# A change to a kernel

A Trainium2 kernel in raw Bass. Each change is traced through the code before it is run; then its result is given, and at the end why.

## The inputs

From the reference program:

~~~python
D_MODEL = 1024
BATCH = 1
SEQ = 256
DEPTH = 2
CTX_LEN = 256
GRID_W = 64
HEAD_DIM = 64
BRANCH_WIDTH = 512
N_BRANCH = 3
CONV_WIDTH = BRANCH_WIDTH
CONV_K = 3
NA_HEADS = BRANCH_WIDTH // HEAD_DIM
NA_WIDTH = NA_HEADS * HEAD_DIM
NA_ROWS_MAX = 8
NA_COLS = 16
NA_QCOL_BLOCK = 16
NA_KCOL_BLOCK = 32
SW_Q_HEADS = BRANCH_WIDTH // HEAD_DIM
SW_KV_HEADS = 2
SW_Q_WIDTH = SW_Q_HEADS * HEAD_DIM
SW_KV_WIDTH = SW_KV_HEADS * HEAD_DIM
SW_WINDOW = 128
SW_BLOCK = 128
ROPE_BASE = 10000.0
ROPE_AXIS_FREQS = HEAD_DIM // 4
N_EXPERTS = 16
EXPERT_FF = 1024
CAPACITY_FACTOR = 2
RMS_EPS = 1e-6
NEG = -1e30
IN_SPLITS = [CONV_WIDTH] * 3 + [NA_WIDTH] * 3 + [SW_Q_WIDTH, SW_KV_WIDTH, SW_KV_WIDTH] + [D_MODEL] * N_BRANCH
IN_WIDTH = 3 * CONV_WIDTH + 3 * NA_WIDTH + SW_Q_WIDTH + 2 * SW_KV_WIDTH + N_BRANCH * D_MODEL
kernel_name = 'hybrid_dit_conv_natten_swa_ec_moe'
_drawn_inputs = setup_inputs
def setup_inputs(seed: int = 0) -> dict:
    key = jax.random.key(seed)
    ks = jax.random.split(key, 19)
    D = D_MODEL
    def nrm(k, shape, scale):
        return jax.random.normal(k, shape, jnp.float32) * scale
    return {
        'x': nrm(ks[0], (BATCH, SEQ, D), 1.0),
        'c': nrm(ks[1], (BATCH, D), 1.0),
        'ctx': nrm(ks[2], (BATCH, CTX_LEN, D), 1.0),
        'c_ctx': nrm(ks[3], (D,), 1.0),
        'w_ada': nrm(ks[4], (DEPTH, D, 6 * D), 0.5 * D ** -0.5),
        'b_ada': nrm(ks[5], (DEPTH, 6 * D), 0.02),
        'g_mix': 1.0 + nrm(ks[6], (DEPTH, D), 0.02),
        'w_in': nrm(ks[7], (DEPTH, D, IN_WIDTH), D ** -0.5),
        'conv_w': nrm(ks[8], (DEPTH, CONV_K, CONV_WIDTH), CONV_K ** -0.5),
        'na_rpb': nrm(ks[9], (DEPTH, NA_HEADS, 2 * NA_ROWS_MAX - 1, 2 * NA_COLS - 1), 0.1),
        'sw_sink': nrm(ks[10], (DEPTH, SW_Q_HEADS), 0.5),
        'w_branch': nrm(ks[11], (DEPTH, N_BRANCH, BRANCH_WIDTH, D), BRANCH_WIDTH ** -0.5),
        'w_out': nrm(ks[12], (DEPTH, D, D), D ** -0.5),
        'g_ffn': 1.0 + nrm(ks[13], (DEPTH, D), 0.02),
        'w_router': nrm(ks[14], (DEPTH, D, N_EXPERTS), D ** -0.5),
        'w_exp_gate': nrm(ks[15], (DEPTH, N_EXPERTS, D, EXPERT_FF), D ** -0.5),
        'w_exp_up': nrm(ks[16], (DEPTH, N_EXPERTS, D, EXPERT_FF), D ** -0.5),
        'w_exp_down': nrm(ks[17], (DEPTH, N_EXPERTS, EXPERT_FF, D), EXPERT_FF ** -0.5),
        'g_final': 1.0 + nrm(ks[18], (D,), 0.02),
    }
def setup_inputs(seed=0):
    import zlib
    import numpy as np
    out = dict(_drawn_inputs(seed))
    spreads = {}
    factors = {'g_mix': 4.159, 'na_rpb': 45.019, 'sw_sink': 8.0, 'g_ffn': 5.275, 'g_final': 8.302}
    for name, (base, spread) in spreads.items():
        noise = np.random.default_rng([zlib.crc32(name.encode()), seed]).standard_normal(out[name].shape)
        drawn = base * np.exp(spread * noise) if base else spread * noise
        out[name] = __import__('jax').numpy.asarray(drawn.astype(out[name].dtype))
    for name, factor in factors.items():
        out[name] = (out[name] * factor).astype(out[name].dtype)
    return out
~~~

## The kernel

This version passes the check below. Parts that the changes do not touch are left out, as marked.

~~~python
from contextlib import ExitStack
import numpy as np
import concourse.bass as bass
from concourse import mybir
D = 1024
SEQ = 256
CTX = 256
TOK = SEQ + CTX
DEPTH = 2
GRID_W = 64
HD = 64
BW = 512
# ... lines 13 to 15 left out
KD = D // 128
KB = BW // 128
NTT = TOK // 128
# ... lines 19 to 22 left out
SLOT = 4096
NSLOT = 8
# ... lines 25 to 27 left out
ORDER = [[2, 3, 6, 7, 4, 5, 0, 1], [3, 6, 7, 4, 5, 0, 1, 2]]
NCH = 6 * NE
NBLK = 3
COL = dict(ab=0, ac=512, ax=1024, nq=1536, nk=2048, nv=2560, sq=3072, sk=3584, sv=3712, gate=3840)
SH1, SC1, GT1, SH2, SC2, GT2V = range(6)
def shape_constants():
# ... lines 34 to 47 left out
    swmask = np.where(np.abs(q - t[None, None, :]) <= 128, 0.0, NEG).astype(np.float32)
    c = p[:, None] % GRID_W
    kc = t[None, :] % GRID_W
    start = np.clip(c - 8, 0, GRID_W - 16)
    namask = np.where((kc >= start) & (kc < start + 16), 0.0, NEG).astype(np.float32)
    sel = np.zeros((128, 2, 128), np.float32)
    for s in range(2):
        sel[s::32, s, :] = 1.0
    slots = np.tile(np.arange(1, CAP + 1, dtype=np.float32), (128, 1))
    flat = [ident, rope.reshape(128, -1), rot, swmask.reshape(128, -1), namask, sel.reshape(128, -1), slots]
# ... lines 58 to 64 stand in the diff
                 nk=None, ns=None, ntt=None, o_ready=None, o_ready_need=None, ord=None, out=None, out_tile=None, p=None,
                 parts=None, pt_before=None, qt=None, ready=None, recent=None, ref=None, rope=None, rot_tile=None, s=None,
                 set=None, sets=None, slot=None, split_end=None, src=None, sum=None, tile=None, tiles=None, u=None, unit=None,
                 units=None, used_tile=None, v=None, v_ready=None, which=None, width=None, x_updated=None):
        self.ac_tile = ac_tile
        self.act = act
        self.arrive = arrive
        self.arrived = arrived
        self.at = at
# ... lines 74 to 79 stand in the diff
        self.br = br
        self.c_tile = c_tile
        self.chunk = chunk
        self.code = code
        self.col = col
        self.d = d
        self.d_tile = d_tile
        self.dve = dve
        self.end = end
        self.expert = expert
# ... lines 90 to 95 left out
        self.hts = hts
# ... lines 97 to 99 left out
        self.kind = kind
        self.kk = kk
        self.l = l
        self.layer = layer
# ... lines 104 to 108 left out
        self.mods = mods
# ... lines 110 to 113 left out
        self.ntt = ntt
# ... lines 115 to 133 left out
        self.src = src
# ... lines 135 to 143 left out
        self.which = which
        self.width = width
        self.x_updated = x_updated
class Plan:
    def __init__(self):
        self.steps = [[] for _ in range(DEPTH + 1)]
        self.layer = 0
        self.tiles = self.turn = self.act = self.dve = 0
        self.recent = [None] * NBLK
        self.blocks = []
        self.chunks = []
        self.arrive = [0] * NWIN
        self.top = 0
        self.occupants = []
        self.units = self.sets = self.biases = 0
        self.mods = 0
        self.bias_unit = [None] * 4
        self.ropes = 0
        self.obs = 0
        self.sums = 0
        self.turns = 0
        self.gt_free = None
        self.pt_before = [None, None]
        self.deferred = []
        self.scored = self.turned = None
    def add(self, kind, **kw):
        s = Step(kind=kind, layer=self.layer, **kw)
        self.steps[self.layer].append(s)
        return s
    def tile(self, act=False, dve=False, bank=None):
        n = self.tiles
        self.tiles += 1
        own = bank is None
        if own:
            bank = self.turn % NBLK
            self.turn += 1
        t = Step(n=n, bank=bank, before=self.recent[bank] if own else None, ready=n + 1, act=None, dve=None)
        if act:
            self.act += 1
            t.act = self.act
        if dve:
            self.dve += 1
            t.dve = self.dve
        if own:
            self.recent[bank] = t
        return t
    def load(self, parts, place=None, free=None):
        size = sum(shape[0] * shape[1] for _, shape, _ in parts)
        if place is None:
            if self.top + size > STREAM[self.layer] * SLOT:
                self.top = 0
            lo, hi = self.top, self.top + size
            self.top = hi
        else:
            lo, hi = place, place + size
        i = len(self.chunks) % NWIN
        self.arrive[i] += 16 * len(parts)
        before = [free] if free else [c for a, b, c in self.occupants if a < hi and lo < b]
        if len(self.chunks) >= NWIN:
            before.append(self.chunks[-NWIN])
        self.occupants = [o for o in self.occupants if not (lo <= o[0] and o[1] <= hi)]
        c = Step(n=i, at=lo, arrived=self.arrive[i], before=before, parts=parts, split_end=None, used_tile=None)
        self.occupants.append((lo, hi, c))
        self.chunks.append(c)
        self.add("load", chunk=c)
        return c
    def block(self, chunk, at, width, col, kk, n, src, out, tile, **kw):
        b = Step(b=len(self.blocks), chunk=chunk, at=at, width=width, col=col, kk=kk, n=n, src=src, tile=tile, out=out, **kw)
        self.blocks.append(b)
        chunk.split_end = b.b + 1
        return b
    def flush(self):
        todo, self.deferred = self.deferred, []
        for f in todo:
            f()
def ksteps(P, b):
    return [("k", b, k) for k in range(b.kk)]
WAHEAD = 2
NWS = WAHEAD + 1
def make_plan():
    P = Plan()
    def finish_block(b):
# ... lines 226 to 234 left out
        elif b.out in ("sk", "sq"):
            def rope():
# ... lines 237 to 240 left out
                P.add("finish", blk=b)
            P.deferred.append(rope)
    def emit(atom):
        kind = atom[0]
        if kind == "k":
            P.add("k", blk=atom[1], k=atom[2])
        elif kind == "done":
            finish_block(atom[1])
        elif kind == "call":
            atom[1]()
        else:
            raise ValueError(kind)
    def run(atoms):
        for a in atoms:
            emit(a)
    def ada(l, c, loaded=None):
        def go():
            halves = loaded or [P.load([(0, (4, 512), ("w_ada", l, 512 * c, 512, 4 * r, 4))]) for r in range(2)]
            v, half = c // 2, c % 2
            mm = P.tile(dve=True)
            for ch in halves:
                ch.used_tile = mm.ready
            s = P.add("ada", l=l, v=v, half=half, chunk=halves, tile=mm)
            def turn():
                if v == GT2V:
                    s.out = [P.tile(dve=True) for _ in range(2)]
                else:
                    s.out = [P.tile(dve=True) for _ in range(2 if v == SC2 else 1)]
                    P.mods += len(s.out)
                P.add("ada2", l=l, v=v, half=half, out=s.out, tile=mm)
            P.deferred.append(turn)
        return go
    def window_load(l, c):
        return l, c, [P.load([(0, (4, 512), ("w_ada", l, 512 * c, 512, 4 * r, 4))]) for r in range(2)]
    def window_ada(l, c, pieces):
        mm = P.tile(act=True)
        for ch in pieces:
            ch.used_tile = mm.ready
        P.turns += 1
        s = Step(kind="wada", layer=P.layer, l=l, v=c // 2, half=c % 2, chunk=pieces, tile=mm, turned=P.turns)
        if s.v != GT2V:
            P.mods += 1
        return s
    for l in range(DEPTH):
        P.layer = l
        last = l == DEPTH - 1
        NT = SEQ if last else TOK
# ... lines 288 to 305 stand in the diff
                b = P.block(ch[i // 2], 0, 256, 128 * (i % 2), 8, NT, "h", name, t, i=i)
                if name == "ac":
                    ac_tiles[i:] = [t]
                b.ac_tile = ac_tiles[i]
                if name == "ab":
                    P.obs += 1
# ... lines 312 to 317 stand in the diff
                        emit(one)
                        emit(two)
                        P.steps[l] += turns[k + 5:k + 6]
                    turns = []
                    run([("done", head), ("done", b)])
                else:
                    run(ksteps(P, b) + [("done", b)])
        o_conv = P.obs
        ch = col_chunk("nv")
        sv = None
        for i in range(KB + 1):
            if i == KB:
                ch = P.load([(0, (8, 128), ("w_in", l, COL["sv"], 128))])
            b = P.block(ch[i // 2] if i < KB else ch, 0, 256 if i < KB else 128, 128 * (i % 2) if i < KB else 0, 8, TOK, "h", "v", P.tile(act=True), i=i)
            run(ksteps(P, b) + [("done", b)])
            sv = b
        def qk(br, p, l=l, NT=NT):
            info = Step(br=br, p=p)
            atoms = []
            if br == "na":
                ch = P.load([(0, (8, 128), ("w_in", l, COL["nq"] + 128 * p, 128)),
                             (1024, (8, 128), ("w_in", l, COL["nk"] + 128 * p, 128))])
                for j, (name, n) in enumerate((("nq", NT), ("nk", TOK))):
                    t = None
                    b = P.block(ch, 1024 * j, 128, 0, 8, n, "h", name, None, p=p, info=info)
                    atoms += [("call", (lambda b=b: open_tile(b, dict(act=True, dve=True))))] + ksteps(P, b)
# ... lines 344 to 346 left out
                    atoms.append(("call", fin))
            else:
                names = (("sk", TOK),) if p == 0 else ()
                names += (("sq", NT),)
                parts = []
                for j, (name, n) in enumerate(names):
                    c = COL["sk"] if name == "sk" else COL["sq"] + 128 * p
                    parts.append((1024 * j, (8, 128), ("w_in", l, c, 128)))
                ch = P.load(parts)
                for j, (name, n) in enumerate(names):
                    b = P.block(ch, 1024 * j, 128, 0, 8, n, "h", name, None, p=p, info=info)
                    atoms += [("call", (lambda b=b: open_tile(b, dict(act=True))))] + ksteps(P, b)
                    atoms.append(("done", b))
# ... lines 360 to 362 left out
        def dpair(i, d2, l=l, NT=NT):
            gch = P.load([(0, (8, 256), ("w_in", l, COL["gate"] + D * i + 256 * d2, 256))])
            rch = P.load([(0, (4, 256), ("w_branch", l * 3 + i, 256 * d2, 256))])
            atoms = []
            for j in range(2):
                d = 2 * d2 + j
                g = P.block(gch, 0, 256, 128 * j, 8, NT, "h", "gate", None, i=i, d=d)
                atoms += [("call", (lambda b=g: open_tile(b, dict(act=True))))] + ksteps(P, g)
# ... lines 371 to 440 left out
        P.o_need = {0: o_conv}
# ... lines 442 to 480 left out
        P.c_tile = P.tiles
# ... lines 482 to 485 left out
        ch = [P.load([(0, (8, 512), ("w_out", l, 512 * half, 512))]) for half in range(2)]
# ... lines 487 to 497 left out
        else:
            soon = {}
            for d, c in ((3, 0), (5, 1)):
                at_ = SLOT * ORDER[l][2 + c]
# ... lines 502 to 507 left out
        for d in range(8):
            out_tile = P.tile(dve=True) if d else None
            b = P.block(ch[d // 4], 0, 512, 128 * (d % 4), 8, NT, "m", "out", P.tile(act=True), d=d, ord=8 * l + d)
            steps = ksteps(P, b)
            run(steps[:4])
            if d:
                prior.out_tile = out_tile
                P.add("finish", blk=prior)
            run(steps[4:])
            if d == 0:
                P.add("router_weights", mods=P.mods)
            b.mods = P.mods
            run([("done", b)])
# ... lines 521 to 524 left out
            if d == 5:
                P.add("presquare", d=0, ntt=2 * ns, x_updated=halved)
            if d == 6:
                P.add("presquare", d=1, ntt=2 * ns, x_updated=prior.out_tile.dve)
            if d == 4:
                halved = prior.out_tile.dve
            if d in soon:
                soon[d]()
                expert_load(*soon[d, "c"])
                late.append(window_load(l + 1, len(late) + 2))
# ... lines 535 to 538 left out
        P.add("finish", blk=prior)
# ... lines 540 to 542 left out
        lt, at = P.tile(dve=True), P.tile(dve=True, bank=3)
        late = [window_ada(*a) for a in late]
        P.add("route", ns=ns, l=l, early=late, lt=lt, at=at, code=P.tile(dve=True))
        for c in range(len(early), NSLOT):
            j = ORDER[l][c]
            if j < STREAM[l]:
                expert_load(*[o for a, b, o in P.occupants if a < SLOT * (j + 1) and SLOT * j < b and o.expert is None])
            else:
                expert_load(Step(used_tile=dense_end))
        m = P.add("moe", ns=ns, tiles=P.tiles,
                  c_tile=stage_c_end, d_tile=dense_end, recent=list(P.recent), act=P.act, dve=P.dve)
        P.occupants = [(SLOT * j, SLOT * (j + 1), Step(expert=l, slot=ORDER[l].index(j))) for j in range(NSLOT)]
        P.recent = [None] * NBLK
        P.top = 0
    P.layer = DEPTH
    P.add("final")
    P.blocks = [s.blk for l in range(DEPTH) for s in P.steps[l] if s.kind == "k" and s.k == 0]
    for i, b in enumerate(P.blocks):
        b.b = i
        b.chunk.split_end = i + 1
    for l in range(DEPTH):
# ... lines 564 to 579 stand in the diff
    f32 = mybir.dt.float32
    f32r = mybir.dt.float32r
    ALU = mybir.AluOpType
    ACT = mybir.ActivationFunctionType
    AX = mybir.AxisListType
    P = make_plan()
    ctx = ExitStack()
    with ctx:
        slab = ctx.enter_context(nc.sbuf_tensor("slab", [128, SLAB], f32))
        del slab
        base = nc.sbuf_base - SLAB * 4
        cursor = [base]
        def region(nbytes):
            at = cursor[0]
            cursor[0] += nbytes
            assert cursor[0] <= base + SLAB * 4, cursor[0] - base
            return at
        def sb(name, shape, at, dt=f32):
            return nc.alloc_sbuf_tensor_at(name, shape, dt, offset=at)
        R_X = region(16384)
# ... lines 600 to 609 left out
        X = sb("X", [128, NTT, D], R_X)
        ring = sb("ring", [128, NSLOT * SLOT], R_RING)
# ... lines 612 to 614 left out
        for l, (n, o_at) in enumerate(((TOK, R_O), (SEQ, R_O + 16384))):
            OH.append([sb(f"OH{l}{i}", [128, KB, n], o_at + 32 * n * i, f32r) for i in range(2)])
            OL.append([sb(f"OL{l}{i}", [128, KB, n], o_at + 32 * n * i + 16 * n, f32r) for i in range(2)])
# ... lines 618 to 621 left out
        AC = sb("AC", [128, KB, TOK], R_Q + 8192)
        U = sb("U", [128, KB, 2, SEQ + 2], R_Q + 16384)
        MH = [sb(f"MH{l}", [128, KD, n], at_, f32r) for l, (n, at_) in enumerate(((TOK, R_Q), (SEQ, R_Q + 16384)))]
        ML = [sb(f"ML{l}", [128, KD, n], at_, f32r) for l, (n, at_) in enumerate(((TOK, R_Q + 16384), (SEQ, R_Q + 24576)))]
        RPBT = [sb(f"RPBT{l}", [8 * RPB_R, RPB_REP, RPB_C], R_O + 16384 + 8192 * l) for l in range(DEPTH)]
        tiled = [nc.dram_tensor(f"rpb_tiled{l}", (8 * RPB_R, RPB_REP * RPB_C), f32, kind="Internal").ap() for l in range(DEPTH)]
        HH = sb("HH", [128, KD, TOK], R_HT, f32r)
        HL = sb("HL", [128, KD, TOK], R_HT + 16384, f32r)
        WH = [sb(f"WH{i}", [128, KD, 128], R_WS + 8192 * i, f32r) for i in range(NWS)]
        WL = [sb(f"WL{i}", [128, KD, 128], R_WS + 8192 * i + 4096, f32r) for i in range(NWS)]
        MRG = sb("MRG", [128, KD, TOK], R_MRG)
# ... lines 633 to 636 left out
        YT = [sb(f"YT{i}", [128, TOK], R_P + 2048 * i) for i in range(2)]
# ... lines 638 to 641 left out
        VT = [sb(f"VT{i}", [128, TOK], at_) for i, at_ in enumerate((R_GT, R_QT))]
# ... lines 643 to 670 left out
        at = [sum(CONST_W[:i]) for i in range(len(CONST_W) + 1)]
# ... lines 672 to 681 left out
        COLS = sb("COLS", [128, NCOLS], region(4 * NCOLS))
# ... lines 683 to 713 left out
        def sem(name):
            return ctx.enter_context(nc.semaphore(name))
        const_in = sem("const_in")
        x_in = sem("x_in")
        ctx_in = sem("ctx_in")
# ... lines 719 to 736 left out
        ht_ready = sem("ht_ready")
# ... lines 738 to 800 left out
        def source(ref):
            name, i, c0, n = ref[:4]
            a = A[name]
# ... lines 804 to 807 left out
        def place(at_, shape):
            return ring[:, at_:at_ + shape[0] * shape[1]].rearrange("p (k n) -> p k n", k=shape[0])
        def block_weights(b):
            return place(b.chunk.at + b.at, (b.kk, b.width))[:, :, b.col:b.col + 128]
        def wait_released(engine, chunks):
            for o in chunks:
                if o.expert is not None:
# ... lines 815 to 819 left out
        def x_tile(d, ntt):
            return X[:, 0:ntt, 128 * d:128 * d + 128]
# ... lines 822 to 824 left out
        block = ctx.enter_context(nc.Block())
        @block.sync
        def _(sp):
            sp.dma_start(CONST[:], A["consts"]).then_inc(const_in, 16)
            r96 = A["b_ada"].rearrange("l (r p) -> (l r) p", p=128)
            sp.dma_start(ROWS[0:96, 0, :], r96).then_inc(const_in, 16)
            sp.dma_start(ROWS[96:112, 0, :], A["g_mix"].rearrange("l (r p) -> (l r) p", p=128)).then_inc(const_in, 16)
            for l in range(DEPTH):
                sp.dma_start(ROWS3[4 * l:4 * l + 4, :], A["b_ada"][l, SH2 * D:GT2V * D].rearrange("(r n) -> r n", n=512)).then_inc(const_in, 16)
            sp.dma_start(ROWS[112:128, 0, :], A["g_ffn"].rearrange("l (r p) -> (l r) p", p=128)).then_inc(const_in, 16)
            sp.dma_start(ROWS3[8:12, :], A["g_ffn"].rearrange("l (r n) -> (l r) n", n=512)).then_inc(const_in, 16)
            sp.dma_start(ROWS[0:8, 1, :], A["c"].rearrange("o (r p) -> (o r) p", p=128)).then_inc(const_in, 16)
            sp.dma_start(ROWS[8:16, 1, :], A["c_ctx"].rearrange("(r p) -> r p", p=128)).then_inc(const_in, 16)
            sp.dma_start(ROWS[16:NROW2, 1, :], A["conv_w"].rearrange("l t (r p) -> (l t r) p", p=128)).then_inc(const_in, 16)
            def load_expert(l, c):
                e, j, at_ = c // 6, c % 6, SLOT * ORDER[l][c % NSLOT]
                src = A[("w_exp_gate", "w_exp_up", "w_exp_down")[j // 2]][l, e, 512 * (j % 2):512 * (j % 2 + 1), :]
                sp.dma_start(ring[:, at_:at_ + SLOT], src.rearrange("(p k) n -> p (k n)", k=4)).then_inc(expert_in[c % NSLOT], 16)
            for l in range(DEPTH + 1):
# ... lines 844 to 855 stand in the diff
                            sp.dma_start(SINK[:].rearrange("p l h -> p (l h)"),
                                         bcast_rows(A["sw_sink"].rearrange("l h -> (l h)"))).then_inc(late_const_in, 16)
                    elif s.kind == "gt2_bias":
                        sp.wait_ge(pv_ready, s.sets)
                        row = A["b_ada"][s.l, GT2V * D:(GT2V + 1) * D]
                        for q in range(2):
                            sp.dma_start(GT2[:, q, :], bcast_rows(row)).then_inc(gt2_in, 16)
                    elif s.kind == "router_load":
                        sp.wait_ge(blk_ready, s.c_tile)
                        sp.dma_start(WRN[:], A["w_router"][l].rearrange("(k p) e -> p k e", p=128)).then_inc(wrn_in, 16)
                    elif s.kind == "expert_load":
                        wait_released(sp, s.early)
                        load_expert(l, s.d)
                    elif s.kind == "moe":
                        for c in range(NSLOT, NCH):
                            sp.wait_ge(chunk_used, NCH * l + c - NSLOT + 1)
                            load_expert(l, c)
                    elif s.kind == "final":
                        sp.wait_ge(chunk_used, NCH * DEPTH)
                        sp.dma_start(GF[:], bcast_rows(A["g_final"])).then_inc(gf_in, 16)
                        sp.wait_ge(x_added, SCB0[DEPTH] + 2)
                        sp.dma_start(out.rearrange("o (t p) d -> p (o t) d", p=128), XN[:, 0:2, :]).then_inc(out_written, 16)
                        sp.wait_ge(out_written, 16)
        @block.gpsimd
        def _(pool):
            waited_layer = 0
            turned_to = []
            def mask(x):
                if x.bias == 1:
                    pool.wait_ge(const_in, 16 * NCONST)
                pool.wait_ge(bias_in[x.bias % 2], 32 * ((x.bias + 1) // 2 if x.bias % 2 else x.bias // 2))
                nc.gpsimd.tensor_tensor(BIAS[x.at][:], BIAS[x.at][:], NAM, ALU.add).then_inc(bias_ready, 1)
            for l in range(DEPTH):
                pool.dma_start(RPB[:, l, :], A["na_rpb"][l].rearrange("h r c -> (h r) c")).then_inc(rpb_in, 16)
# ... lines 890 to 892 left out
            pool.wait_ge(ht_ready, 1)
# ... lines 894 to 897 left out
            for l in range(DEPTH):
                for s in P.steps[l]:
                    if s.kind == "bias":
# ... lines 901 to 907 left out
                        for rr in range(2):
# ... lines 909 to 912 left out
                            pool.dma_start(BIAS[x.at][64 * rr:64 * rr + 64, :].rearrange("p (r k) -> p r k", r=4),
                                           toeplitz).then_inc(bias_in[x.bias % 2], 16)
# ... lines 915 to 921 left out
                    elif s.kind == "router_weights":
                        if l == 0:
                            pool.wait_ge(late_const_in, 16 * (DEPTH + 1))
                        pool.wait_ge(mod_ready, s.mods)
# ... lines 926 to 963 left out
        def _(act):
# ... lines 965 to 970 left out
            def norm(s):
                nc.scalar.activation(PRIME[:, 15 + norms[0]:16 + norms[0]], SLOTS[:, 0:1], ACT.Sqrt)
                for tt in range(s.ntt):
                    if s.layer > 0:
                        act.wait_ge(x_added, SCB0[s.layer] - SPG[s.layer - 1] + 2 * (tt + 1))
                    elif tt % 2 == 0:
                        act.wait_ge((x_in, ctx_in)[tt // 2], 16)
                    last = nc.scalar.activation(XN[:, tt, :], X[:, tt, :], ACT.Square, accum_out=SS[:, tt:tt + 1])
                last.then_inc(sq_ready, 1)
                root(s)
                if s.kind == "norm":
                    act.wait_ge(rs_ready, norms[0])
                    for c in range(2):
                        for tt in range(s.ntt // 2, s.ntt):
                            last = nc.scalar.activation(XN[:, tt, 512 * c:512 * c + 512], X[:, tt, 512 * c:512 * c + 512], ACT.Copy, scale=RS[:, tt:tt + 1])
                        last.then_inc(xn_act, 1)
            def root(s):
                norms[0] += 1
                act.wait_ge(var_ready, norms[0])
                nc.scalar.activation(SD[:, 0:s.ntt], VV[:, 0:s.ntt], ACT.Sqrt).then_inc(std_ready, 1)
            for l in range(DEPTH + 1):
                for s in P.steps[l]:
                    kind = s.kind
                    if kind == "pre":
                        act.wait_ge(blk_ready, s.tile.ready)
                        link(nc.scalar.copy(COLS[:], BLK[s.tile.bank][:, 0:NCOLS]))
                        nc.scalar.activation(TC, COLS[:, C_COND:C_CONV], ACT.Tanh, scale=0.5).then_inc(act_evicted, 1)
                    elif kind == "split":
                        b = s.blk
                        act.wait_ge(w_in[b.chunk.n], b.chunk.arrived)
# ... lines 1001 to 1003 left out
                        nc.scalar.copy(WH[b.b % NWS][:, 0:b.kk, :], w).then_inc(split_hi, 1)
                    elif kind == "norm":
                        norm(s)
                    elif kind == "presquare":
# ... lines 1008 to 1010 left out
                        for tt in range(s.ntt):
                            if s.d == 0:
                                part, junk = X[:, tt, 0:512], SQA[:]
                            else:
                                part, junk = X[:, tt, 512:768], SQA[:, 0:256]
                            square = nc.scalar.activation(junk, part, ACT.Square, accum_out=SSP[:, tt, s.d:s.d + 1])
                            if s.d == 0 or tt < s.ntt - 1:
                                link(square)
                        if s.d == 1:
                            square.then_inc(sq_route, 1)
                    elif kind == "xt":
                        act.wait_ge(blk_ready, s.tile.ready)
# ... lines 1023 to 1029 stand in the diff
                        for q in range(s.ntt // 2):
                            last = nc.scalar.activation(FT[s.k % 2][:, SEQ * q:SEQ * q + SEQ], BLK[s.tile.bank][:, SEQ * q:SEQ * q + SEQ], ACT.Identity,
                                                        scale=MOD[:, l, SC1, s.k, q:q + 1], bias=MOD[:, l, SH1, s.k, q:q + 1])
                        last.then_inc(act_evicted, 1)
                    elif kind == "done":
                        b = s.blk
                        if b.out in ("ac", "v", "nq", "nk", "sk", "sq", "gate", "out"):
                            act.wait_ge(blk_ready, b.tile.ready)
                            t = BLK[b.tile.bank]
                        if b.out == "ac":
                            nc.scalar.copy(AC[:, b.i, 0:b.n], t[:, 0:b.n]).then_inc(act_evicted, 1)
# ... lines 1041 to 1063 left out
                        elif b.out == "out":
                            act.wait_ge(mod_ready, b.mods)
# ... lines 1066 to 1069 left out
                    elif kind == "finish" and s.blk.rope:
                        b = s.blk
# ... lines 1072 to 1107 left out
                    elif kind == "route":
# ... lines 1109 to 1116 left out
                        def late_bank(i):
                            a = s.early[i]
                            act.wait_ge(blk_ready, a.tile.ready)
                            nc.scalar.copy(MBW[i % 2][:], BLK[a.tile.bank][:]).then_inc(act_evicted, 1)
# ... lines 1121 to 1159 left out
        def _(dve):
# ... lines 1161 to 1166 left out
            def norm(ntt):
                counts["norm"] += 1
                dve.wait_ge(sq_ready, counts["norm"] - counts["route"])
                root(ntt)
            def root(ntt):
                n = counts["norm"]
                nc.vector.tensor_scalar(VV[:, 0:ntt], SS[:, 0:ntt], 1.0 / D, EPS, ALU.mult, ALU.add).then_inc(var_ready, 1)
# ... lines 1174 to 1179 left out
                nc.vector.tensor_tensor(RS[:, 0:ntt], RS[:, 0:ntt], NW[:, 0:ntt], ALU.mult).then_inc(rs_ready, 1)
                dve.wait_ge(rs_ready, n)
            def finish_modulation(s, turned, sums, reduced, natural=False):
# ... lines 1183 to 1185 left out
                bias, gain = COLS[:, c0:c0 + 4], COLS[:, g0:g0 + 4]
# ... lines 1187 to 1189 left out
                elif s.v in (SH2, SC2):
                    bias, gain = ffn[:, 4 * s.l + 2 * (s.v - SH2) + s.half, :], ffn[:, 8 + 2 * s.l + s.half, :]
                bias, gain = (v.unsqueeze(2).broadcast_to((128, 4, 2)) for v in (bias, gain))
# ... lines 1193 to 1204 left out
            for l in range(DEPTH + 1):
                for s in P.steps[l]:
# ... lines 1207 to 1219 left out
                    elif kind == "ada":
                        dve.wait_ge(blk_ready, s.tile.ready)
                        nc.vector.tensor_copy(MB[:], BLK[s.tile.bank][:]).then_inc(dve_evicted, 1)
                    elif kind == "ada2":
                        if s.v == GT2V:
                            for q in range(2):
# ... lines 1226 to 1230 left out
                                nc.vector.tensor_tensor(g2, BLK[s.out[q].bank][:], g2, ALU.add).then_inc(dve_evicted, 1)
# ... lines 1232 to 1244 left out
                    elif kind == "trmod":
                        dve.wait_ge(act_evicted, s.tile.act)
                        link(nc.vector.tensor_copy(HH[:, s.k, :], FT[s.k % 2][:]))
                        nc.vector.tensor_tensor(HL[:, s.k, :], FT[s.k % 2][:], HH[:, s.k, :].bitcast(f32), ALU.subtract).then_inc(ht_ready, 1)
                    elif kind == "done":
# ... lines 1250 to 1254 left out
                        if b.out == "ax":
# ... lines 1256 to 1258 left out
                            dve.wait_ge(act_evicted, b.ac_tile.act)
# ... lines 1260 to 1305 left out
                    elif kind == "finish":
                        b = s.blk
                        ns = b.n // SEQ
                        if b.out == "v":
                            dve.wait_ge(blk_ready, b.out_tile.ready)
                            dst = V[:, :, 128 * b.i:128 * b.i + 128] if b.i < KB else VS[:]
                            nc.vector.tensor_copy(dst, BLK[b.out_tile.bank][:].rearrange("p (t c) -> p t c", t=NTT)).then_inc(dve_evicted, 1)
# ... lines 1313 to 1329 left out
                        elif b.out == "out":
                            dve.wait_ge(blk_ready, b.out_tile.ready)
                            xs = x_tile(b.d, 2 * ns)
                            nc.vector.tensor_tensor(xs, xs, BLK[b.out_tile.bank][:, 0:b.n].rearrange("p (t c) -> p t c", t=2 * ns), ALU.add).then_inc(dve_evicted, 1)
# ... lines 1334 to 1337 left out
                    elif kind == "router_bias":
                        dve.wait_ge(blk_ready, s.tile.ready)
                        nc.vector.tensor_reduce(SUMJ[:], IDENT.rearrange("p (j r) -> p r j", j=4), AX.X, ALU.add).then_inc(summer_ready, 1)
                        nc.vector.tensor_copy(BR, BLK[s.tile.bank][:, 0:2 * NE].rearrange("p (q e) -> p q e", q=2)).then_inc(dve_evicted, 1)
                    elif kind == "score":
# ... lines 1343 to 1349 left out
                        if x.qt < 2:
                            if x.u >= 2:
                                dve.wait_ge(turn_ready, x.u - 1)
                            if x.bias:
                                dve.wait_ge(bias_ready, x.bias)
# ... lines 1355 to 1358 left out
                            nc.vector.tensor_reduce(NM[u2], MX[u2], AX.X, ALU.max, negate=True).then_inc(max_ready, 1)
                        elif x.br == "na":
                            if x.u >= 2:
                                dve.wait_ge(turn_ready, x.u - 1)
                            nc.vector.tensor_reduce(NM[u2], sc[:, 0:CTX], AX.X, ALU.max, negate=True).then_inc(max_ready, 1)
# ... lines 1364 to 1389 left out
                    elif kind == "route":
                        ns, ntt = s.ns, 2 * s.ns
# ... lines 1392 to 1413 left out
                        dve.wait_ge(blk_ready, s.at.ready)
                        nc.vector.tensor_copy(WK[0:R, :], BLK[s.at.bank][0:R, 0:SEQ]).then_inc(dve_evicted, 1)
                        dve.wait_ge(dve_evicted, s.at.dve)
# ... lines 1417 to 1423 left out
                        nc.vector.tensor_copy(CODT[:, :, 0:ns, :].rearrange("p j s e -> p j (s e)"),
                                              BLK[s.code.bank][:, 0:64].rearrange("p (j r) -> p j r", j=2)[:, :, 0:R]).then_inc(dve_evicted, 1)
# ... lines 1426 to 1442 left out
                    elif kind == "moe":
# ... lines 1444 to 1457 left out
                        for e in range(NE):
# ... lines 1459 to 1477 left out
                            if eo == 3:
                                i = 0
                                for q in range(s.ns):
                                    for j in range(2):
                                        for h in range(2):
                                            dve.wait_ge(sc_ready, g * spg + (sc0 + i + 1))
                                            xs = X[:, 2 * q + j, 512 * h:512 * h + 512]
                                            nc.vector.tensor_tensor(xs, xs, SCB[i % 2][:], ALU.add).then_inc(x_added, 1)
                                            i += 1
                    elif kind == "final":
                        norm(2)
                        dve.wait_ge(gf_in, 16)
                        for tt in range(2):
                            nc.vector.scalar_tensor_tensor(XN[:, tt, :], X[:, tt, :], RS[:, tt:tt + 1], GF[:], ALU.mult, ALU.mult).then_inc(x_added, 1)
        @block.tensor
        def _(pe):
            mm = nc.tensor.matmul
            def open_tile(t):
                if t.before is not None:
                    sem_, v = released(t.before)
                    pe.wait_ge(sem_, v)
                return BLK[t.bank]
            def modulation(s, halves=(0, 1)):
                t = open_tile(s.tile) if 0 in halves else BLK[s.tile.bank]
                for ch in s.chunk:
                    pe.wait_ge(w_in[ch.n], ch.arrived)
                w = [place(ch.at, (4, 512)) for ch in s.chunk]
                for kk in halves:
                    for j in range(4):
                        last = mm(t[32 * j:32 * j + 32, :], CS[:, 2 * j + kk, :], w[j // 2][:, 2 * (j % 2) + kk, :], start=kk == 0, stop=kk == 1,
                                  tile_position=(0, 32 * j))
                if 1 in halves:
# ... lines 1510 to 1516 stand in the diff
                        pe.wait_ge(const_in, 16 * NCONST)
                        t = open_tile(s.tile)
                        nc.tensor.transpose(t[:, 0:NROW1], ROWS[0:NROW1, 0, :], IDENT[0:NROW1, 0:NROW1])
                        nc.tensor.transpose(t[:, NROW1:C_FFN], ROWS[0:NROW2, 1, :], IDENT[0:NROW2, 0:NROW2])
                        for k in range(4):
                            last = nc.tensor.transpose(t[:, C_FFN + NROW3 * k:C_FFN + NROW3 * k + NROW3], ROWS3[:, k::4], IDENT[0:NROW3, 0:NROW3])
                        last.then_inc(blk_ready, 1)
                        pe.wait_ge(cs_ready, 1)
                    elif kind == "ada":
                        modulation(s)
                    elif kind == "xt":
                        pe.wait_ge(dve_evicted, s.blk.out_tile.dve)
# ... lines 1529 to 1533 left out
                    elif kind == "logits":
# ... lines 1535 to 1538 left out
                        for j in range(4):
                            last = mm(LGB[32 * j:32 * j + 32, 0:n], WS2[:, 4 * s.d + j, :, :].rearrange("p q e -> p (q e)"), XT[:, 4 * s.d + j, 0:n],
# ... lines 1541 to 1543 left out
                    elif kind == "router_bias":
                        t = open_tile(s.tile)
                        for k in range(KD):
                            last = mm(t[:, 0:2 * NE], SLOTS[:, 0:1].broadcast_to((128, 128)), SHW[:, k, :, :].rearrange("p q e -> p (q e)"),
                                      start=k == 0, stop=k == KD - 1)
                        last.then_inc(blk_ready, 1)
                    elif kind == "ada2":
                        pe.wait_ge(dve_evicted, s.tile.dve)
                        if s.v == GT2V:
                            for q in range(2):
                                t = open_tile(s.out[q])
                                mm(t[:], SELB[:, q, :], MB[:], start=True, stop=True).then_inc(blk_ready, 1)
# ... lines 1556 to 1566 left out
                    elif kind == "norm":
                        xn += 2
                    elif kind == "trmod":
                        if s.k in (0, KD // 2):
                            for sem_ in (xn_ready, xn_act):
                                pe.wait_ge(sem_, xn - (s.k == 0))
                        t = open_tile(s.tile)
                        for tt in range(s.ntt):
                            last = nc.tensor.transpose(t[:, 128 * tt:128 * tt + 128], XN[:, tt, 128 * s.k:128 * s.k + 128], IDENT)
                        last.then_inc(blk_ready, 1)
                    elif kind == "k":
                        b, k = s.blk, s.k
                        if k == 0:
                            open_tile(b.tile)
                            pe.wait_ge(split_lo, b.b + 1)
                            if b.src[0] == "o":
# ... lines 1583 to 1597 stand in the diff
                        b = s.blk
                        if b.out == "v" or b.out == "out":
                            pe.wait_ge(act_evicted, b.tile.act)
                            t, src = open_tile(b.out_tile), VT[b.i % 2] if b.out == "v" else YT[b.d % 2]
                            for tt in range(b.n // 128):
                                last = nc.tensor.transpose(t[:, 128 * tt:128 * tt + 128], src[:, 128 * tt:128 * tt + 128], IDENT)
                            last.then_inc(blk_ready, 1)
                        elif b.out in ("sk", "sq"):
                            pe.wait_ge(act_evicted, b.tile.act)
                            t = open_tile(b.rot_tile)
                            mm(t[:, 0:SEQ], ROT, QT[:, 0:SEQ], start=True, stop=True).then_inc(blk_ready, 1)
                    elif kind == "score":
# ... lines 1610 to 1613 left out
                        q0, k0 = 128 * x.qt, TOK - x.nk
                        for part in range(2):
                            if x.br == "na":
                                q, k = dup[x.p % 2][:, part, x.hh, q0:q0 + 128], stk[x.p % 2][:, x.hh, k0:TOK]
                            else:
                                q, k = stk[x.p % 2][:, x.hh, q0:q0 + 128], dup[0][:, part, x.p // 2, k0:TOK]
                            last = mm(SB_[x.u % 2][:, 0:x.nk], q, k, start=part == 0, stop=part == 1)
# ... lines 1621 to 1629 left out
                    elif kind == "pv":
# ... lines 1631 to 1635 left out
                        for c in range(n):
                            for hh in range(2):
# ... lines 1638 to 1640 left out
                                last = mm(PVB[64 * hh:64 * hh + 64, 0:SEQ], v, buf[:, hh, c, :], start=c == 0, stop=c == n - 1,
                                          tile_position=(0, 64 * hh))
                        last.then_inc(pv_ready, 1)
                    elif kind == "route":
                        R = NE * s.ns
                        def turn_late(i):
                            a = s.early[i]
                            pe.wait_ge(act_evicted, a.tile.act)
                            if a.v == GT2V:
                                last = mm(LATE[i][:], SELB[:, 0, :], MBW[i % 2][:], start=True, stop=True)
# ... lines 1651 to 1783 left out
~~~

## The check

Each version is built for the chip and then run in the instruction-level simulator with its race detector on. The run must end, and the outputs must be finite and agree with the reference within bounds. A version can fail by a data race, a semaphore race, a deadlock, NaN or inf, wrong values, a read of memory that it has not written, or a refusal by the build. The simulator fills memory that was never written with NaN and refuses most reads of bytes that still belong to an earlier tile. The race detector takes semaphore waits and drains, with what follows from them, as order. Queue order serves between TensorE's matmuls and transposes, except in the row-tile case below; on another engine it does not order a compute instruction's write after an earlier compute instruction's read, whatever the distance. It also counts as data races, when nothing orders them, two engines on one PSUM bank and 32-partition quadrant, reads included; two matmuls from different row tiles of one tiling mode into one bank and quadrant; and two Pool instructions in which different Q7 cores both read or both write the same 16 partitions, the cores being counted from each operand's start partition. A wait on an engine's compute instruction covers its earlier compute instructions. Most reads of SBUF or PSUM bytes last written under another tensor's name are refused, padding included.

## Change 1, to the kernel above

~~~diff
--- before.py
+++ after.py
@@ -58,7 +58,7 @@
     return np.ascontiguousarray(np.concatenate(flat, axis=1))
 CONST_W = [128, 512, 128, 512, 256, 256, CAP]
 class Step:
-    def __init__(self, ac_tile=None, act=None, arrive=None, arrived=None, at=None, b=None, bank=None, before=None, bias=None,
+    def __init__(self, ac_tile=None, act=None, arrive=None, arrived=None, at=None, b=None, bank=None, before=None, head=None, k0=None, bias=None,
                  bias_before=None, blk=None, br=None, c_tile=None, chunk=None, code=None, col=None, d=None, d_tile=None,
                  dve=None, end=None, expert=None, first=None, gate=None, grp=None, gt_free=None, half=None, hh=None, hts=None,
                  i=None, info=None, k=None, kind=None, kk=None, l=None, layer=None, lg=None, lt=None, lts=None, early=None, turned=None, mods=None, n=None, normalised=None,
@@ -74,6 +74,8 @@
         self.b = b
         self.bank = bank
         self.before = before
+        self.head = head
+        self.k0 = k0
         self.bias = bias
         self.bias_before = bias_before
         self.blk = blk
@@ -288,18 +290,52 @@
         P.first_tile = P.tiles
         if l == 0:
             P.add("pre", tile=P.tile(act=True))
-            for c in range(4):
-                ada(0, c)()
-                P.flush()
-                if c == 1:
-                    P.add("norm", which=0, ntt=4)
+            P.add("norm", which=0, ntt=4)
+            at_ = {0: None, 2: 2 * SLOT, 1: 4 * SLOT, 3: 5 * SLOT}
+            def mod_load(c):
+                return [P.load([(0, (4, 512), ("w_ada", 0, 512 * c, 512, 4 * r, 4))], at_[c] and at_[c] + 2048 * r) for r in range(2)]
+            mods = {c: mod_load(c) for c in (0, 2)}
         else:
             P.add("norm", which=0, ntt=4)
-        turns = [Step(kind="trmod", layer=l, which=0, k=k, ntt=4, tile=P.tile(act=True), mods=P.mods, hts=8 * l + k) for k in range(KD)]
+        def turn_in(k0, k1, l=l):
+            return [Step(kind="trmod", layer=l, which=0, k=k, ntt=4, tile=P.tile(act=True), mods=P.mods, hts=8 * l + k) for k in range(k0, k1)]
+        turns = turn_in(0, KD) if l else []
         def col_chunk(name, l=l):
             return [P.load([(0, (8, 256), ("w_in", l, COL[name] + 256 * r, 256))]) for r in range(2)]
         ac_tiles = []
-        for name in ("ac", "ax", "ab"):
+        if l == 0:
+            ch = col_chunk("ac")
+            mods.update((c, mod_load(c)) for c in (1, 3))
+            for c in (0, 2):
+                ada(0, c, mods[c])()
+                P.flush()
+            turns = turn_in(0, 4)
+            low = [P.block(ch[i // 2], 0, 256, 128 * (i % 2), 4, NT, "h", "low", P.tile(bank=7 - i), i=i, k0=0, head=i == 0) for i in range(KB)]
+            P.steps[l] += turns[:3]
+            for k in range(4):
+                emit(("k", low[0], k))
+                emit(("k", low[1], k))
+                P.steps[l] += turns[k + 3:k + 4]
+            for i in (2, 3):
+                run(ksteps(P, low[i]))
+                ada(0, 2 * i - 3, mods[2 * i - 3])()
+                P.flush()
+            turns = turn_in(4, KD)
+            high = []
+            for i in range(KB):
+                t = P.tile(act=True, bank=7 - i)
+                ac_tiles.append(t)
+                high.append(P.block(ch[i // 2], 1024, 256, 128 * (i % 2), 4, NT, "h", "ac", t, i=i, k0=4, head=i == 0, ac_tile=t))
+            P.steps[l] += turns[:3]
+            for k in range(4):
+                emit(("k", high[0], k))
+                emit(("k", high[1], k))
+                P.steps[l] += turns[k + 3:k + 4]
+            turns = []
+            run([("done", high[0]), ("done", high[1])])
+            for i in (2, 3):
+                run(ksteps(P, high[i]) + [("done", high[i])])
+        for name in ("ac", "ax", "ab")[l == 0:]:
             ch = col_chunk(name)
             for i in range(KB):
                 t = P.tile(act=name == "ac", dve=name != "ac", bank=7 - i if turns else None)
@@ -312,6 +348,7 @@
                     b.o_ready = P.obs
                 if turns and i == 0:
                     head = b
+                    b.head = True
                 elif turns:
                     P.steps[l] += turns[:5]
                     for k, (one, two) in enumerate(zip(ksteps(P, head), ksteps(P, b))):
@@ -564,16 +601,18 @@
         out, layer_blocks = [], [s.blk for s in P.steps[l] if s.kind == "k" and s.k == 0]
         ahead = {a.b: c for a, c in zip(layer_blocks[1:], layer_blocks[WAHEAD + 1:])}
         for s in P.steps[l]:
-            second = s.kind == "k" and s.blk is layer_blocks[1]
+            second = s.kind == "k" and s.blk in (layer_blocks[1:2] if l else [layer_blocks[1], layer_blocks[5]])
             if s.kind == "k" and s.k == 0 and s.blk.b in ahead and not second:
+                if l == 0 and s.blk is layer_blocks[2]:
+                    out.append(Step(kind="split", layer=l, blk=layer_blocks[3]))
                 out.append(Step(kind="split", layer=l, blk=ahead[s.blk.b]))
             if s.kind == "trmod" and s.k == 0:
                 out += [Step(kind="split", layer=l, blk=b) for b in layer_blocks[:2]]
             out.append(s)
-            if s.kind == "trmod" and s.k == KD - 1:
+            if s.kind == "trmod" and s.k == (KD - 1 if l else 3):
                 out.append(Step(kind="split", layer=l, blk=layer_blocks[2]))
-            if s.kind == "done" and s.blk is layer_blocks[0]:
-                out.append(Step(kind="split", layer=l, blk=ahead[layer_blocks[1].b]))
+            if s.kind == "done" and s.blk is layer_blocks[0 if l else 4]:
+                out.append(Step(kind="split", layer=l, blk=ahead[layer_blocks[1 if l else 5].b]))
         P.steps[l] = out
     return P
 def hybrid_dit_kernel(nc, A, out):
@@ -844,12 +883,12 @@
                 for s in P.steps[l]:
                     if s.kind == "load":
                         c = s.chunk
+                        if s.chunk is P.chunks[0]:
+                            sp.dma_start(X[:, 0:2, :], A["x"].rearrange("o (t p) d -> p (o t) d", p=128)).then_inc(x_in, 16)
+                            sp.dma_start(X[:, 2:4, :], A["ctx"].rearrange("o (t p) d -> p (o t) d", p=128)).then_inc(ctx_in, 16)
                         wait_released(sp, c.before)
                         for at_, shape, ref in c.parts:
                             sp.dma_start(place(c.at + at_, shape), source(ref)).then_inc(w_in[c.n], 16)
-                        if s.chunk is P.chunks[3]:
-                            sp.dma_start(X[:, 0:2, :], A["x"].rearrange("o (t p) d -> p (o t) d", p=128)).then_inc(x_in, 16)
-                            sp.dma_start(X[:, 2:4, :], A["ctx"].rearrange("o (t p) d -> p (o t) d", p=128)).then_inc(ctx_in, 16)
                         if s.chunk is P.chunks[7]:
                             for l_ in range(DEPTH):
                                 sp.dma_start(WR[:, l_, :, :].rearrange("p (h k) e -> p h k e", k=4), A["w_router"][l_].rearrange("(h p k) e -> p h k e", p=128, k=4)).then_inc(late_const_in, 16)
@@ -1023,7 +1062,7 @@
                         nc.scalar.copy(XT[:, s.d, 0:SEQ * s.ns], BLK[s.tile.bank][:, 0:SEQ * s.ns]).then_inc(act_evicted, 1)
                     elif kind == "trmod":
                         act.wait_ge(blk_ready, s.tile.ready)
-                        if s.k == 0:
+                        if s.k in (0, KD // 2):
                             act.wait_ge(mod_ready, s.mods)
                         if s.hts > 1:
                             act.wait_ge(ht_ready, s.hts - 1)
@@ -1510,7 +1549,6 @@
                     last.then_inc(blk_ready, 1)
             xn = xt_act = 0
             for l in range(DEPTH):
-                first_block = True
                 for s in P.steps[l]:
                     kind = s.kind
                     if kind == "pre":
@@ -1583,15 +1621,15 @@
                                 pe.wait_ge(o_ready, b.o_ready_need)
                         if b.src == "m" and b.d == 0:
                             pe.wait_ge(ml_ready, KD * l + k + 1)
-                        if first_block and b.src == "h":
-                            pe.wait_ge(ht_ready, KD * l + k + 1)
-                            first_block = k < KD - 1 or b.i == 0
+                        k0 = b.k0 or 0
+                        if b.head:
+                            pe.wait_ge(ht_ready, KD * l + k0 + k + 1)
                         hi, lo = {"h": (HH, HL), "m": (MH[l], ML[l]), "o0": (OH[l][0], OL[l][0]), "o1": (OH[l][1], OL[l][1]),
                                   "o2": (OH[l][0], OL[l][0])}[b.src]
                         t, wh, wl = BLK[b.tile.bank][:, 0:b.n], WH[b.b % NWS][:, k, :], WL[b.b % NWS][:, k, :]
-                        mm(t, wh, hi[:, k, 0:b.n], start=k == 0, stop=False)
-                        mm(t, wh, lo[:, k, 0:b.n], start=False, stop=False)
-                        last = mm(t, wl, hi[:, k, 0:b.n], start=False, stop=k == b.kk - 1)
+                        mm(t, wh, hi[:, k0 + k, 0:b.n], start=k0 + k == 0, stop=False)
+                        mm(t, wh, lo[:, k0 + k, 0:b.n], start=False, stop=False)
+                        last = mm(t, wl, hi[:, k0 + k, 0:b.n], start=False, stop=k == b.kk - 1 and b.out != "low")
                         if k == b.kk - 1:
                             last.then_inc(blk_ready, 1)
                     elif kind == "finish":
~~~

### Trace

1. Hunks in order.
- `Step` gains `head` and `k0`.
- Layer 0 opening: `norm` moves before the modulations. `w_ada` pieces load at chosen ring places. "ac" is split into `low` (k 0 to 3) and `high` (k 4 to 7) blocks in banks 7, 6, 5, 4. The four ada steps are redistributed.
- `b.head = True` marks the head block on the generic path (layer 1).
- Split schedule: extra splits around layer blocks 1, 2 and 5, touching WH/WL slots (NWS = 3).
- SP: the X loads move before chunk 0 (`x_in`, `ctx_in`).
- ACT trmod: `mod_ready` is also waited at k = 4.
- PE: `first_block` is removed. `k0` offsets the reads of HH/HL and the start flag, `head` selects the `ht_ready` wait, and low blocks never stop.

2. Ring placement. Each `w_ada` piece holds 4·512 = 2048 elements. For c = 0, `at_[c] and ...` gives None, so its pieces land at 0 and 2048 with top = 4096. For c = 2 they land at 8192 and 10240. The "ac" chunks are 8·256 = 2048 each, at 4096 and 6144. For c = 1 they are at 16384 and 18432, and for c = 3 at 20480 and 22528. The ring has 8·4096 = 32768 elements. Nothing overlaps, and the later "ax" at 0 finds c = 0 as an occupant, whose `used_tile` is set in `ada`. This closes.

3. Accumulation across the two tiles. Low block i starts with `start=k0 + k == 0` at k = 0. High has k0 = 4, so every start is False and it adds into bank 7 - i. Low 0 and high 0 share bank 7, and the tiles n9 to n12 use banks 7 to 4, outside the NBLK = 3 rotation. The trmod and ada tiles use banks 0 to 2, so no `first_mm` of theirs clears the bits in banks 4 to 7; the Trainium skill's PSUM page limits the clear to one 2 KiB bank and the quadrants written. Whether BLK has distinct entries 4 and 5 is in a left-out line; entries 6 and 7 were already used. The sums themselves are right.

4. ht waits. low[0] is head with k0 = 0 and waits `ht_ready` 1 to 4. low[1] follows it k by k on PE. high[0] waits 5 to 8. For k = 3 the trmod turn is emitted after low[0] and low[1] at k = 0, so it precedes the wait for 4 on PE. The high half has the same shape. This closes.

5. Weight splits. layer_blocks are low0..3, high0..3, then ax. Splits 0 and 1 come before trmod 0, 2 after trmod 3, 3 and 4 before low2's first k step, 5 before low3, 6 before high0, 7 after `done` of high0, and 8 before high2. The order is 0 to 8 with none missing. The slot-reuse waits are in left-out lines. The indices are consistent.

6. Numbering of `blk_ready`. `tile` gives `ready=n + 1` from a single counter at creation, and PE increments once per tile in step order. The two orders must therefore agree. Creations in layer 0:
- pre: n0, ready 1.
- ada c = 0: n1 and its out n2, ready 2 and 3.
- ada c = 2: n3 and n4, ready 4 and 5.
- `turn_in(0, 4)`: n5 to n8, ready 6 to 9.
- `low = [... P.tile(bank=7 - i) ...]`: the list is eager, so n9 to n12, ready 10 to 13.

7. PE increments in step order: pre makes 1; ada and ada2 for c = 0 and c = 2 make 5; trmod 0, 1, 2 make 8. low0 and low1 at k = 0 add nothing, because the increment needs `k == b.kk - 1`. trmod 3 makes 9, low0 at k = 3 makes 10, low1 makes 11. All agree so far.

8. Next is `for i in (2, 3)`. At i = 2, `run(ksteps(P, low[2]))` puts low2's last step in, making 12, which agrees with its ready 12. Then `ada(0, 2 * i - 3, mods[...])()` is ada for c = 1. It creates `mm = P.tile(dve=True)` as n13, ready 14, and `flush` creates the output n14, ready 15. low[3], holding ready 13, is emitted only in the next trip. Does anything else on PE raise the count to 13 before ada c = 1? The steps between low2 and this ada contain no k step, trmod or finish. Splits belong to the converters, not to this counter.

9. Running it. PE executes `modulation(s)` for c = 1, ending in `last.then_inc(blk_ready, 1)`: the count becomes 13. PE's next step is ada2, which begins `pe.wait_ge(dve_evicted, s.tile.dve)`. DVE at this ada executes `dve.wait_ge(blk_ready, s.tile.ready)`, that is ≥ 14, before the `tensor_copy` to MB that would raise `dve_evicted`. The 14th increment can only come from PE work behind the ada2 wait (ada2 itself or low3). PE waits on DVE and DVE on PE.

10. Could `dve_evicted` reach s.tile.dve otherwise? The dve numbers are: c = 0 takes 1 and 2, c = 2 takes 3 and 4, c = 1 takes 5. The dve tiles before it number four, so the value 5 belongs to the stuck copy. Later DVE increments sit behind it on DVE's own stream. Could a tile be renumbered? The closing loop resets `b.b = i` and `split_end` only; `ready` is untouched by the printed lines. The low blocks also pass through no `done`, so no left-out finish code creates or counts a tile for them.

11. Is anything met earlier? `mod_ready` for the first trmods needs 2, from c = 0 and c = 2, both already emitted. ACT's norm waits on `x_in` and `ctx_in`, which SP now issues first. trmod 3 reuses bank 2 after trmod 0's tile (`before` is the recent tile), released by act. w_in for c = 1 arrives from free ring space. No earlier stop or overlapping access appears.

12. Remaining place: the high tiles are created after the turns (n17 to n20, then n21 to n24) and emitted in that order, so that section would agree. The defect is confined to low3's tile being numbered before the ada pair for c = 1 but executed after it.

13. Weighing: the missing fourteenth increment is certain on every schedule and comes in the first blocks of layer 0. The unseen BLK entries 4 and 5 are only a remote build risk. The forecast is a hang, with PE at ada2 for c = 1 and DVE at `blk_ready` ≥ 14.

Verdict before the run: it deadlocks (chance of passing: 3 in 100).

### Result

The version deadlocked.

~~~text
DeadlockException: Deadlock detected!
simulate(): machine quiescent with 17 timeline(s) still parked — deadlock:
  core 0 I-1201: parked on SemWait { wait: SyncWait { sync_type: semaphore, id: 128, ant_name: Some("max_ready"), wait_mode: sem_ge_imm, wait_value: Some(1), wait_reg: None }, receive_overhead_ns: 8 }
  core 0 I-1519: parked on SemWait { wait: SyncWait { sync_type: semaphore, id: 105, ant_name: Some("blk_ready"), wait_mode: sem_ge_imm, wait_value: Some(18), wait_reg: None }, receive_overhead_ns: 4 }
  core 0 I-182: parked on SemWait { wait: SyncWait { sync_type: semaphore, id: 109, ant_name: Some("split_lo"), wait_mode: sem_ge_imm, wait_value: Some(6), wait_reg: None }, receive_overhead_ns: 0 }
  core 0 I-3482: parked on SemWait { wait: SyncWait { sync_type: semaphore, id: 105, ant_name: Some("blk_ready"), wait_mode: sem_ge_imm, wait_value: Some(14), wait_reg: None }, receive_overhead_ns: 7 }
[cut]
~~~

## Trying a fix

Steps 8 and 9 already found this. I-3482, parked on `blk_ready` ≥ 14, fits DVE at c = 1; the ≥ 18 of I-1519 is `trmod` 4, behind it. Creating the tiles of `low[2]` and `low[3]` where they are emitted restores the order and keeps the interleaving. The message is cut.

~~~diff
--- before.py
+++ after.py
@@ -311,5 +311,5 @@
                 P.flush()
             turns = turn_in(0, 4)
-            low = [P.block(ch[i // 2], 0, 256, 128 * (i % 2), 4, NT, "h", "low", P.tile(bank=7 - i), i=i, k0=0, head=i == 0) for i in range(KB)]
+            low = [P.block(ch[i // 2], 0, 256, 128 * (i % 2), 4, NT, "h", "low", P.tile(bank=7 - i) if i < 2 else None, i=i, k0=0, head=i == 0) for i in range(KB)]
             P.steps[l] += turns[:3]
             for k in range(4):
@@ -318,4 +318,5 @@
                 P.steps[l] += turns[k + 3:k + 4]
             for i in (2, 3):
+                low[i].tile = P.tile(bank=7 - i)
                 run(ksteps(P, low[i]))
                 ada(0, 2 * i - 3, mods[2 * i - 3])()
~~~

The ready counts become low2 12, ada c = 1 13 and 14, low3 15, ada c = 3 16 and 17, and `trmod` 4 stays at 18, all in PE's order. The main risk is `NWIN`, which is not printed: SP's likely wait for `split_lo` ≥ 6 is harmless before "ax" or "ab" but fatal before the pieces of c = 3. Left-out split waits are a smaller risk. A pass is likely. Chance of passing: 85 in 100.

The patched version passed the check.

The pass confirms the renumbering and, within the check, that SP's wait is not fatal; what the forecast said of `NWIN` was a guess at a left-out line. It was also wrong that a wait for `split_lo` ≥ 6 before the pieces of c = 3 would be fatal: by the printed step order the sixth split stands before `low[3]`, ahead of the c = 3 ada, so it needs nothing from those pieces. Before the pieces of c = 1 such a wait would be fatal, since DVE's part of that split stands behind the c = 1 ada; before those of c = 3 it would take a wait for the second "ac" chunk, `split_lo` ≥ 8. It does not test the two edits apart; the patched version was not run on a chip. The patch cures the fault and gives up no overlap and no part of the change. Only `low[3]` needed the late tile: `low[2]` is n11 either way. Running `low[3]` before the c = 1 ada would mend it too, at the cost of that interleaving.

## Why change 1 failed

The rule comes from the code: `tile` fixes `ready=n + 1` at creation, while PE raises `blk_ready` once per tile in step order, so the two orders must match. Before the change, `ada` made and emitted its own tiles within one pass of `for c in range(4)`, and the list `turns` was created and emitted in the same order, so no tile was numbered ahead of another that ran first. By the code, a chip executing the same waits would hang too; not run.

The trace in hindsight. The forecast before the run was right, by the real cause. Steps 8 and 9 decided it. No lasting doubt is left from steps 3 and 5: they left BLK entries 4 and 5 and the slot-reuse waits to lines left out, and the patched version, which keeps both, settles these doubts for the check.

To carry over. When a plan numbers semaphore targets at tile creation and a change creates several tiles ahead of their steps, list creation order beside emission order and compare the count at each wait, above all where another tile's steps are emitted between them.
